# A change to a kernel

A Trainium2 kernel in raw Bass. Each change is traced through the code before it is run; then its result is given, and at the end why.

## The inputs

From the reference program:

~~~python
D_MODEL = 1024
BATCH = 1
SEQ = 256
DEPTH = 2
HEAD_DIM = 64
ROT_DIM = HEAD_DIM // 4
ROPE_THETA = 500000.0
NORM_EPS = 1e-6
NEG_INF = -1e30
MOBA_HEADS = 8
MOBA_BLOCK = 256
MOBA_TOPK = 3
MOBA_Q_CHUNK = 32
NSA_HEADS = 8
NSA_KV_HEADS = 2
NSA_GROUP = NSA_HEADS // NSA_KV_HEADS
NSA_CMP_LEN = 32
NSA_CMP_STRIDE = 16
NSA_CMP_HIDDEN = 256
NSA_SEL_BLOCK = 64
NSA_SEL_TOPK = 16
NSA_WINDOW = 512
NSA_Q_CHUNK = 32
NSA_FORCE = 1e4
DIFF_HEADS = 8
DIFF_QK_DIM = HEAD_DIM
DIFF_V_DIM = 2 * HEAD_DIM
DIFF_Q_CHUNK = 128
FFN_HIDDEN = -(-8 * D_MODEL // (3 * 256)) * 256
MOBA_W = MOBA_HEADS * HEAD_DIM
NSA_Q_W = NSA_HEADS * HEAD_DIM
NSA_KV_W = 3 * 2 * NSA_KV_HEADS * HEAD_DIM
NSA_GATE_W = 3 * NSA_HEADS
SPARSE_IN = 3 * MOBA_W + NSA_Q_W + NSA_KV_W + NSA_GATE_W
SPARSE_SPLITS = [MOBA_W, 2 * MOBA_W, 3 * MOBA_W, 3 * MOBA_W + NSA_Q_W, 3 * MOBA_W + NSA_Q_W + NSA_KV_W]
SPARSE_OUT = MOBA_W + NSA_Q_W
DIFF_OUT = DIFF_HEADS * DIFF_V_DIM
GRID_W = 64
CTX_LEN = 256
def setup_inputs(seed=0):
    out = dict(first_inputs(seed))
    for name, value in second_inputs(seed + 1).items():
        if name != "x":
            out[name + "_2"] = value
    return out
def setup_inputs(seed=0):
    import zlib
    import numpy as np
    out = dict(_drawn_inputs(seed))
    spreads = {}
    factors = {'attn_norm': 4.057,
     'moba_q_norm': 8.0,
     'moba_k_norm': 8.0,
     'nsa_q_norm': 8.0,
     'nsa_k_norm': 8.0,
     'nsa_cmp_pos': 7.296,
     'diff_q_norm': 8.0,
     'diff_k_norm': 8.0,
     'diff_out_norm': 5.885,
     'ctx_2': 4.216,
     'norm_g_2': 4.592,
     'pool_scale_2': 8.0,
     'attn_q_g_2': 28.529,
     'attn_k_g_2': 27.093,
     'final_g_2': 8.243}
    for name, (base, spread) in spreads.items():
        noise = np.random.default_rng([zlib.crc32(name.encode()), seed]).standard_normal(out[name].shape)
        drawn = base * np.exp(spread * noise) if base else spread * noise
        out[name] = __import__('jax').numpy.asarray(drawn.astype(out[name].dtype))
    for name, factor in factors.items():
        out[name] = (out[name] * factor).astype(out[name].dtype)
    return out
~~~

## The kernel

This version passes the check below. Parts that the changes do not touch are left out, as marked.

~~~python
from contextlib import ExitStack
import numpy as np
import concourse.bass as bass
from concourse import mybir
F32 = mybir.dt.float32
F32R = mybir.dt.float32r
BF16 = mybir.dt.bfloat16
I32 = mybir.dt.int32
ALU = mybir.AluOpType
ACT = mybir.ActivationFunctionType
AX = mybir.AxisListType.X
P = 128
D = 1024
S = 256
TT = S // P
# ... lines 16 to 18 left out
HD = 64
HD2 = 128
SP_IN = 2840
NCMP = 15
EPS = 1e-6
NEG = -1e30
# ... lines 25 to 37 left out
def shape_constants():
# ... lines 39 to 46 left out
    neg = np.full((P, 2, 16), NEG, np.float32)
    ok = np.zeros((P, 2, 16), np.float32)
    for t in range(TT):
        valid = (np.arange(NCMP) * 16 + 31)[None, :] <= (t * P + i)[:, None]
        neg[:, t, :NCMP] = np.where(valid, 0.0, NEG)
        ok[:, t, :NCMP] = valid
    put("cmp_neg", neg)
    put("cmp_ok", ok)
    half = HD2 // 2
    inv = (np.float32(10000.0) ** (-np.arange(0, half, 2, dtype=np.float32) / np.float32(half))).astype(np.float32)
# ... lines 57 to 64 left out
    put("sel1", np.tile((i % 32 == 1).astype(np.float32)[:, None], (1, P)))
    spread = np.zeros((P, P), np.float32)
    for n in range(NCMP):
        spread[n, n::16] = 1.0
# ... lines 69 to 75 stand in the diff
        for t in range(S):
            lo, hi = max(t - w // 2, 0), min(t + w - w // 2, S)
            pool[g, lo:hi, t] += np.float32(1.0) / np.float32(hi - lo)
            pool[g, t, t] -= 1.0
    pool = pool.reshape(4, TT, P, S).transpose(2, 0, 1, 3).reshape(P, 4 * TT * S)
    return c, np.ascontiguousarray(pool)
def build(nc, x, c, positions, ada_w, ada_b, attn_norm, ffn_norm, ffn_w_gate, ffn_w_up, ffn_w_down,
# ... lines 83 to 88 left out
    with stack:
# ... lines 90 to 92 left out
        def sem(name):
            if name not in sems:
                sems[name] = stack.enter_context(nc.semaphore(name))
            return sems[name]
# ... lines 97 to 136 left out
        gsig = sb("gsig", [P, TT, 24])
        kcs = sb("kcs", [P, 32])
        vcr = sb("vcr", [16, 2 * HD])
        w2k = sb("w2k", [P, 2, 2, HD])
        w2v = sb("w2v", [P, 2, HD])
        cmp_m = sb("cmp_m", [P, 16])
        ps = stack.enter_context(nc.psum_tensor("ps", [P, 8, 512], F32))
# ... lines 144 to 146 left out
        def wk(a, n):
            return work[:, a:a + n]
        ident = const("ident")
        D_BANKS = (4, 5, 6, 2)
        ADA_BANK = 7
        H_BANKS = (2, 0, 1, 3)
        T_BANKS = (6, 0, 1, 3)
        xn = wk(12288, 2048).rearrange("p (t n) -> p t n", t=TT)
        full = wk(14336, 2048).rearrange("p (k n) -> p k n", k=KT)
        hid = wk(0, 8192)
        final_g = wk(8192, D)
        r0 = wk(0, TT * SP_IN).rearrange("p (t n) -> p t n", t=TT)
        qt0 = wk(5680, 4608).rearrange("p (r n) -> p r n", r=18)
        cmp_s = wk(10288, 256).rearrange("p (t h n) -> p t h n", t=TT, h=8)
# ... lines 161 to 167 stand in the diff
        kvc = wk(0, 2048).rearrange("p (t n) -> p t n", t=TT)
        kvl = wk(2048, 2048).rearrange("p (t n) -> p t n", t=TT)
        q3 = wk(4096, 2048).rearrange("p (t n) -> p t n", t=TT)
        qt3 = wk(6144, 2048).rearrange("p (r n) -> p r n", r=8)
        kt3 = wk(8192, 2048).rearrange("p (r n) -> p r n", r=4)
# ... lines 173 to 175 left out
        def seg(name, kind, srcs, count, width=1024):
            base = segs[-1]["base"] + segs[-1]["count"] if segs else 0
            segs.append(dict(name=name, kind=kind, srcs=srcs, count=count, base=base, width=width))
# ... lines 179 to 191 left out
        for s_ in range(2):
# ... lines 193 to 206 left out
        def unit_parts(s_, i, dst):
            kind = s_["kind"]
            if s_["name"] == "out0" and i >= 2:
                half = [sp_w_out[0][512 + 256 * m + 128 * (i - 2):640 + 256 * m + 128 * (i - 2), :].rearrange("(k d) n -> d k n", d=HD) for m in range(2)]
# ... lines 211 to 220 left out
            if kind == "pair":
                at = (i // 2) * 256
                return [(dst, s_["srcs"][i % 2][:, :, at:at + 256])]
            at = i * 256
# ... lines 225 to 236 left out
        def lo_wait(eng, u, half):
            eng.wait_ge(lo_ready, 2 * u + 1 + half)
# ... lines 239 to 243 left out
        for s_ in segs:
# ... lines 245 to 254 left out
        EXTRA = []
# ... lines 256 to 297 left out
        for s_ in range(2):
# ... lines 299 to 310 left out
        PLACE = {item: at for at, item in enumerate(ORDER)}
# ... lines 312 to 315 left out
        def raw_view(kind, n):
            return wraw[:, PLACE[(kind, n)] % RAW_SLOTS, :]
        def raw_wait(eng, kind, n):
            at = PLACE[(kind, n)]
            eng.wait_ge(raw_full[at % RAW_SLOTS], RAW_COUNT[at])
        extra_used = sem("extra_used")
# ... lines 322 to 340 left out
        ROW_PANELS = [n for n, k_ in enumerate(PANEL_KIND) if k_ == "rows"]
# ... lines 342 to 347 left out
        def q_groups(stage):
# ... lines 349 to 353 left out
            k = [([src[:, t, h * P:(h + 1) * P] for src in (kvc, kvl) for t in range(TT)], kt3[:, h, :]) for h in range(4)]
            return q + k
        def sparse_source(r, t):
            if r < 8:
                return [r0[:, t, r * P:(r + 1) * P]]
            if 12 <= r < 14:
                at = (KS, KW)[r - 12]
                return [r0[:, t, at:at + P]]
# ... lines 362 to 368 stand in the diff
        def opens(i):
            return i < 4 or i % 2 == 0
        def closes(i):
            return i < 4 or i % 2 == 1
        class Att:
            pass
        def att(stage):
# ... lines 376 to 378 left out
            a.turned, a.pT, a.pv = sem(f"a{stage}_turned"), sem(f"a{stage}_pT"), sem(f"a{stage}_pv")
            a.taken, a.mixed = sem(f"a{stage}_taken"), sem(f"a{stage}_mixed")
            a.steps = {0: 12, 1: 8, 3: 8}[stage]
            a.width = 512 if stage == 3 else 384
            a.maps = 1 if stage == 1 else 2
# ... lines 384 to 391 stand in the diff
            a.pt = wk(base, 2 * a.maps * a.width).rearrange("p (b m n) -> p b m n", b=2, m=a.maps)
            a.scale = float(HD2 if stage == 3 else HD) ** -0.5
            return a
# ... lines 395 to 398 left out
        def heads_of(layer, n):
            if layer == 0:
# ... lines 401 to 404 left out
                return views, HD, [wk(7728 + 1024 * t, 1024) for t in range(TT)], gains[:, 0:2, :] if n == 0 else None, n
            if layer == 1:
                views = [r1[:, t, 1024 * n:1024 * n + 1024].rearrange("p (a b d) -> p a b d", a=1, b=16) for t in range(TT)]
                return views, HD, [wk(6144 + 2048 * t, 1024) for t in range(TT)], gains[:, 6 + n:7 + n, :], 5 + n
            rows, gn, nh = ((kvc, 1, 4), (q3, 0, 8), (kvl, 1, 4))[n]
            views = [rows[:, t, 0:nh * P].rearrange("p (a b d) -> p a b d", a=1, b=nh) for t in range(TT)]
            return views, HD2, [wk(6144 + 1024 * t, 1024) for t in range(TT)], gains2[:, gn:gn + 1, :], 14 + n
# ... lines 412 to 416 left out
        def _(sp):
# ... lines 418 to 430 left out
            def freed(kind, n):
                if kind == "w":
                    lo_wait(sp, n, 1)
                else:
                    sp.wait_ge(extra_used, n + 1)
            def unit_dma(u):
                s_ = seg_of(u)
                dst = raw_view("w", u)[:, 0:unit_width(s_)].rearrange("p (k n) -> p k n", k=unit_split(s_))
                for to, src in unit_parts(s_, u - s_["base"], dst):
                    sp.dma_start(to, src).then_inc(raw_full[PLACE[("w", u)] % RAW_SLOTS], 16)
            def extra_dma(r):
                kind, a, b = EXTRA[r]
                if kind == "ada":
                    src = adaw[a // 6][2 * b * P:(2 * b + 2) * P, :].rearrange("(k p) n -> p k n", p=P)[:, :, a % 6 * D:(a % 6 + 1) * D]
                    to = raw_view("a", r).rearrange("p (k n) -> p k n", k=2)
                else:
                    src = w1c[a][:, b * 8:(b + 1) * 8, :]
                    to = raw_view("a", r).rearrange("p (k e) -> p k e", k=8)
                sp.dma_start(to, src).then_inc(raw_full[PLACE[("a", r)] % RAW_SLOTS], 16)
            def small_loads():
                g = sem("gains_landed")
                rows = [moba_q_norm[0:1], moba_k_norm[0:1], nsa_q_norm[0:1], nsa_k_norm[0, 0:1], nsa_k_norm[0, 1:2],
                        nsa_k_norm[0, 2:3], diff_q_norm[0:1], diff_k_norm[0:1]]
                for n, row in enumerate(rows):
                    sp.dma_start(gains[:, n, :], row.to_broadcast([P, HD])).then_inc(g, 16)
                sp.dma_start(gains2[:, 0, :], attn_q_g_2[0:1].to_broadcast([P, HD2])).then_inc(g, 16)
                sp.dma_start(gains2[:, 1, :], attn_k_g_2[0:1].to_broadcast([P, HD2])).then_inc(g, 16)
                sp.dma_start(gain_o[:, :], diff_out_norm[0:1].to_broadcast([P, HD2])).then_inc(g, 16)
                for n in range(4):
                    sp.dma_start(lam_p[:, n, :], diff_lambda[0, n:n + 1].to_broadcast([P, HD])).then_inc(g, 16)
# ... lines 461 to 474 left out
            sp.dma_start(final_g, final_g_2.rearrange("(a n) -> a n", a=1).to_broadcast([P, D])).then_inc(sem("final_landed"), 16)
# ... lines 476 to 482 left out
        def _(act):
# ... lines 484 to 489 left out
            def link(ins):
                chained[0] += 1
                ins.then_inc(chain, 1)
                act.wait_ge(chain, chained[0])
            def split_half(u, h):
# ... lines 495 to 497 left out
                nc.scalar.activation(whi[:, u % SPLIT_SLOTS, part], raw_view("w", u)[:, part], ACT.Copy).then_inc(hi_ready, 1)
            def split_to(last):
                while split_next[0] <= min(last, UNITS - 1):
                    u = split_next[0]
                    split_next[0] += 1
                    raw_wait(act, "w", u)
# ... lines 504 to 514 left out
            def hidden_out(s_, i):
# ... lines 516 to 524 left out
                else:
# ... lines 526 to 530 left out
                    at = 512 * i
                    nc.scalar.activation(hid[:, at:at + 512], hbuf[:, b, :], ACT.Square).then_inc(hid_done, 1)
# ... lines 533 to 566 left out
            def sparse_turn(g):
                r, bank, _ = SPARSE_TURNS[g]
                act.wait_ge(sem("turned0"), g + 1)
                nc.scalar.activation(qt0[:, r:r + 2, :].rearrange("p a b -> p (a b)"), ps[:, bank, :], ACT.Copy).then_inc(sem("turn_act0"), 1)
            def panel_rows(rows, col, width):
                act.wait_ge(tile0_done, ROW_PANELS.index(panel_no[0]) + 1)
                for h in range(2):
                    w = min(512, width - 512 * h)
                    nc.scalar.activation(rows[:, 0, col + 512 * h:col + 512 * h + w], ps[:, D_BANKS[h], 0:w], ACT.Copy).then_inc(act_emptied, 1)
            def next_panel():
                panel_no[0] += 1
            def norm_rows():
# ... lines 579 to 602 left out
                if n < len(NORMS):
                    act.wait_ge(sem("rstd0"), n + 1)
                    for h in range(2):
                        cols = slice(512 * h, 512 * h + 512)
                        nc.scalar.activation(xn[:, 0, cols], res[:, strm, 0, cols], ACT.Identity, bias=0.0, scale=rstat[:, 0:1]).then_inc(sem("xn_ready0"), 1)
            def norm_columns():
                n = norm_no[0] - 1
                strm, l, f = NORMS[n]
                for b in (1, 2, 3):
# ... lines 612 to 614 left out
                    for k in (2 * b, 2 * b + 1):
                        shift = 0.0 if n in PLAIN else modT[:, l, strm, f, 0, k:k + 1]
                        ins = nc.scalar.activation(full[:, k, :], ps[:, T_BANKS[b], (k % 2) * S:(k % 2 + 1) * S], ACT.Identity,
                                                   bias=shift, scale=modA[:, l, strm, f, k:k + 1])
# ... lines 619 to 632 left out
            def turns(stage):
                for g, (_, dst) in enumerate(q_groups(stage)):
                    if g % 2 == 0:
                        act.wait_ge(sem(f"turned{stage}"), g + 1)
                        d = dst if len(dst.shape) == 2 else dst.rearrange("p a b -> p (a b)")
                        nc.scalar.activation(d, ps[:, g % 4, :], ACT.Copy).then_inc(sem(f"turn_act{stage}"), 1)
            def sparse_attention():
# ... lines 640 to 650 stand in the diff
                def copy_pt(i):
                    act.wait_ge(a.turned, i + 1)
                    if i >= 2:
                        act.wait_ge(a.pv, i - 1)
                    nc.scalar.activation(a.pt[:, i % 2, :, :], ps[:, 4:6, 0:a.width], ACT.Copy).then_inc(a.pT, 1)
# ... lines 656 to 658 left out
                for i in range(a.steps + a.lag + 1):
                    if i < a.steps:
                        exps(i)
                    if i == 2:
                        act.wait_ge(extra_used, 4 * CMP_AFTER + 4)
                        nc.scalar.activation(hide, ps[0:64, 6, 256:512], ACT.Exp, scale=-1.0).then_inc(sem("cmp_exp1"), 1)
                    if i == 6:
                        act.wait_ge(sem("cmp_shift"), 1)
                        nc.scalar.activation(cmp_s, cmp_s, ACT.Exp, scale=float(HD) ** -0.5).then_inc(sem("cmp_exp"), 1)
                    if a.lag <= i < a.steps + a.lag:
                        copy_pt(i - a.lag)
                    if i > a.lag and closes(i - a.lag - 1):
                        out_hi(i - a.lag - 1)
                    if i in (8, 9):
                        split_to(end_of("in0_2") + i - 7)
            def attention(stage):
                a = ATT[stage]
                def exps(i):
                    act.wait_ge(a.negmax, i + 1)
                    if i >= 2:
                        if stage == 1:
                            act.wait_ge(a.mixed, i - 1)
                        else:
                            act.wait_ge(a.turned, i - 1)
                    for m in range(2):
                        bank = 2 * (i % 2) + m
# ... lines 685 to 688 left out
                        for lo, hi, r in spans:
                            col = 4 * i + 2 * m + r if stage != 3 else 2 * i + m
                            bias = rowmax[:, i % 2, 2 * m + r:2 * m + r + 1] if stage != 3 else rowmax[:, i % 2, m:m + 1]
                            ins = nc.scalar.activation(a.p[:, i % 2, m, lo:hi], ps[:, bank, lo:hi], ACT.Exp, bias=bias,
                                                       scale=a.scale, accum_out=rowsum[:, col:col + 1])
                    ins.then_inc(a.exps, 1)
                def copy_pt(i):
                    act.wait_ge(a.turned, i + 1)
                    if i >= 2:
                        act.wait_ge(a.pv, i - 1)
                    if stage == 1:
                        src = ps[:, 4 + i % 2, 0:a.width]
                        dst = a.pt[:, i % 2, 0, :]
                    else:
                        src = ps[:, 4:6, 0:a.width]
                        dst = a.pt[:, i % 2, :, :]
                    nc.scalar.activation(dst, src, ACT.Copy).then_inc(a.pT, 1)
# ... lines 706 to 739 left out
            nc.scalar.activation(gsig[:, :, :], r0[:, :, NG:SP_IN], ACT.Exp, scale=-1.0).then_inc(sem("gsig_exp"), 1)
# ... lines 741 to 755 left out
            nc.scalar.activation(lam_s[:, 2:4], lam_s[:, 0:2], ACT.Exp).then_inc(sem("lam_exp"), 1)
# ... lines 757 to 799 left out
        def _(pool):
# ... lines 801 to 812 left out
            def pool_loads(name):
                lo_wait(pool, by_name[name]["base"] + by_name[name]["count"] - 1, 1)
                pool.dma_start(wk(0, 2048), pool_mats).then_inc(sem("pool_landed"), 16)
                pool.dma_start(wk(2048, D), pool_scale_2[0:1].to_broadcast([P, D])).then_inc(sem("pool_landed"), 16)
# ... lines 817 to 825 left out
        def _(dve):
# ... lines 827 to 840 left out
            def link(ins):
                need(put(ins))
            def vector_out(n=1):
                for _ in range(n):
                    g = vector_no[0]
                    vector_no[0] += 1
                    dve.wait_ge(extra_used, EXTRA.index(("ada", g, 3)) + 1)
                    dve.wait_ge(bias_landed[g % MOD_SLOTS], bias_count(g))
                    m = modrow[:, g % MOD_SLOTS, :]
                    nc.vector.tensor_tensor(m, ps[:, ADA_BANK, 0:256], m, ALU.add).then_inc(mod_rows, 1)
            def columns(l, f):
                dve.wait_ge(ada_turn, 2 * l + f + 1)
                for strm in range(2 if l >= 2 else 1):
                    src = ps[:, ADA_BANK, :].rearrange("p (w q j r) -> p w q j r", w=2, q=2, r=32)[:, :, :, :, strm]
                    for w in range(2):
                        dst = modT[:, l, strm, f, w, :].rearrange("p (j q) -> p q j", q=2)
# ... lines 857 to 878 left out
            def hidden_out(s_, i):
# ... lines 880 to 886 left out
                at = 512 * n
                nc.vector.tensor_tensor(hid[:, at:at + 512], ps[:, H_BANKS[i % 4], :], hbuf[:, n % 2, :], ALU.mult).then_inc(hid_done, 1)
# ... lines 889 to 915 left out
            def panel_rows(rows, col, width):
                dve.wait_ge(unit_done, panel_end[panel_no[0]])
                panel_no[0] += 1
                for h in range(2):
                    w = min(512, width - 512 * h)
                    nc.vector.tensor_copy(rows[:, 1, col + 512 * h:col + 512 * h + w], ps[:, D_BANKS[2 + h], 0:w]).then_inc(dve_emptied, 1)
            def half_sum(t):
# ... lines 923 to 925 left out
                nc.vector.tensor_scalar(root[:, 2 + t:3 + t], sums[:, n % 2, t, 0:1], EPS, None, ALU.add).then_inc(sem("half_sum"), 1)
            def residual(strm, follow=True):
# ... lines 928 to 940 left out
                for t in range(TT):
                    for h in range(2):
# ... lines 943 to 951 left out
                        nc.vector.tensor_tensor(res[:, strm, t, cols], res[:, strm, t, cols], tmp[:, t, cols], ALU.add).then_inc(sem("res_ready"), 1)
# ... lines 953 to 993 left out
            def norm_columns():
                n = norm_no[0] - 1
                strm, l, f = NORMS[n]
                if n in PLAIN:
                    s_ = (n - 4) // 2
                    dve.wait_ge(sem("pool_landed"), 32 * (s_ + 1))
                    for h in range(2):
                        dve.wait_ge(gate_psum, 2 * (4 + 2 * s_) + h + 1)
                        nc.vector.tensor_tensor(gate_b[:, 512 * h:512 * h + 512], ps[:, D_BANKS[h], :], wk(2048 + 512 * h, 512), ALU.mult).then_inc(sem("pool_gate"), 1)
                def modulated(k):
                    src = ps[:, T_BANKS[k // 2], (k % 2) * S:(k % 2 + 1) * S]
# ... lines 1005 to 1024 left out
            def head_norm(layer, h, parts):
                views, width, sq, g, _ = heads_of(layer, h)
# ... lines 1027 to 1041 left out
                for part in parts:
                    if part == 0:
                        dve.wait_ge(head_squares, TT * (HEADS.index((layer, h)) + 1))
# ... lines 1045 to 1056 left out
            def rotate(views, cos, sin, tmp, half):
                for v, c_, s_, z in zip(views, cos, sin, tmp):
                    a, b = v.shape[1], v.shape[2]
                    x1, x2 = v[:, :, :, 0:half], v[:, :, :, half:2 * half]
                    cb, sb_ = c_.to_broadcast([P, a, b, half]), s_.to_broadcast([P, a, b, half])
                    zz = [z[:, n * a * b * half:(n + 1) * a * b * half].rearrange("p (a b d) -> p a b d", a=a, b=b) for n in range(4)]
# ... lines 1063 to 1067 left out
                    ins = nc.vector.tensor_tensor(x2, zz[2], zz[3], ALU.add)
                link(ins)
            def turns(stage):
                for g, (_, dst) in enumerate(q_groups(stage)):
                    if g % 2 == 1:
                        dve.wait_ge(sem(f"turned{stage}"), g + 1)
                        d = dst if len(dst.shape) == 2 else dst.rearrange("p a b -> p (a b)")
                        nc.vector.tensor_copy(d, ps[:, g % 4, :]).then_inc(sem(f"turn_dve{stage}"), 1)
            def sparse_turn(g):
# ... lines 1077 to 1095 stand in the diff
                flat = cmp_s.rearrange("p t h n -> p (t h) n")
                if i == 2:
                    dve.wait_ge(sem("cmp_exp1"), 1)
                    link(nc.vector.tensor_scalar(hide, hide, 1.0, None, ALU.add))
                    link(nc.vector.reciprocal(hide, hide))
                    nc.vector.tensor_tensor(hidr, ps[0:64, 6, 256:512], hide, ALU.mult).then_inc(sem("cmp_silu"), 1)
                elif i == 3:
                    dve.wait_ge(sem("cmp_hidT"), 1)
# ... lines 1104 to 1120 stand in the diff
                    dve.wait_ge(sem("cmp_vrep"), 1)
                    nc.vector.tensor_tensor(vbd, ps[:, ADA_BANK, 0:128].rearrange("p (c x) -> p c x", c=1).to_broadcast([P, 4, P]),
                                            const("headmask").rearrange("p (j x) -> p j x", j=4), ALU.mult).then_inc(sem("cmp_vbd"), 1)
                    okm = const("cmp_ok").rearrange("p (t c n) -> p t c n", t=TT, c=1)
                    dve.wait_ge(sem("cmp_exp"), 1)
                    for t in range(TT):
                        ins = nc.vector.tensor_tensor(cmp_s[:, t], cmp_s[:, t], okm[:, t].to_broadcast([P, 8, 16]), ALU.mult)
                    link(ins)
# ... lines 1129 to 1136 stand in the diff
                    nc.vector.tensor_copy(cmp_T.rearrange("p (t n) -> p t n", t=TT), ps[:, ADA_BANK, 0:256].rearrange("p (t n) -> p t n", t=TT)).then_inc(sem("cmp_pT"), 1)
            def sparse_attention():
                a = ATT[0]
                def maxima(i):
# ... lines 1141 to 1147 left out
                    nc.vector.tensor_scalar(rowmax[:, i % 2, :], rowmax[:, i % 2, :], -a.scale, None, ALU.mult).then_inc(a.negmax, 1)
                def scale(i):
                    dve.wait_ge(a.exps, i + 1)
                    cf = coef[:, i % 2, :]
                    link(nc.vector.reciprocal(cf, rowsum[:, 4 * i:4 * i + 4]))
                    if i >= 4:
                        at = 8 * (1 + i % 2) + (i - 4) // 2
                        gs = gsig[:, :, at:at + 5:4].rearrange("p t m -> p m t")
# ... lines 1156 to 1162 stand in the diff
                    dve.wait_ge(sem("out_hi0"), k + 1)
                    nc.vector.tensor_tensor(hT_lo[:, k, :], ps[:, 6, 0:S], hT_hi[:, k, :].bitcast(F32), ALU.subtract).then_inc(sem("out_lo0"), 1)
                for i in range(a.steps + a.lag + 2):
                    if i in (10, 12):
                        vector_out()
# ... lines 1168 to 1177 stand in the diff
                        link(nc.vector.reciprocal(gsig[:, :, :], gsig[:, :, :]))
                    if i > a.lag + 1 and closes(i - a.lag - 2):
                        out_lo(i - a.lag - 2)
                    if 1 <= i <= a.steps:
                        scale(i - 1)
# ... lines 1183 to 1187 left out
            def attention(stage):
                a = ATT[stage]
                def maxima(i):
# ... lines 1191 to 1194 left out
                    if stage == 3:
                        link(nc.vector.tensor_reduce(rowmax[:, i % 2, 0:2], ps[:, b:b + 2, :], AX, ALU.max))
                        nc.vector.tensor_scalar(rowmax[:, i % 2, 0:2], rowmax[:, i % 2, 0:2], -a.scale, None, ALU.mult).then_inc(a.negmax, 1)
                    else:
# ... lines 1199 to 1201 left out
                        nc.vector.tensor_scalar(rowmax[:, i % 2, :], rowmax[:, i % 2, :], -a.scale, None, ALU.mult).then_inc(a.negmax, 1)
                def mix(i):
                    dve.wait_ge(a.exps, i + 1)
                    if i >= 2:
                        dve.wait_ge(a.turned, i - 1)
                    cf = coef[:, i % 2, :]
# ... lines 1208 to 1216 left out
                def take(i):
# ... lines 1218 to 1225 left out
                    else:
                        cf = coef[:, i % 2, 0:2]
                        link(nc.vector.reciprocal(cf, rowsum[:, 2 * i:2 * i + 2]))
                        nc.vector.tensor_tensor(q3[:, :, i * P:(i + 1) * P], ps[:, 6, 0:256].rearrange("p (t d) -> p t d", t=TT),
                                                cf.rearrange("p (t c) -> p t c", c=1).to_broadcast([P, TT, P]), ALU.mult).then_inc(a.taken, 1)
# ... lines 1231 to 1239 left out
                dve.wait_ge(a.taken, a.steps)
# ... lines 1241 to 1271 left out
            for part in (c1, c2, c3):
                link(nc.vector.scalar_tensor_tensor(out=trig_t[:, :, :, :], in0=rev, scalar=-part, in1=trig_t[:, :, :, :], op0=ALU.mult, op1=ALU.add))
            link(nc.vector.tensor_scalar(trig_t[:, 0, :, :], trig_t[:, 0, :, :], TWO_PI / 4, None, ALU.add))
# ... lines 1275 to 1283 left out
            rot0 = [wk(9776 + 512 * t, 512) for t in range(TT)]
# ... lines 1285 to 1288 left out
                views = head_norm(0, n, parts)
                if 3 in parts:
                    rotate([v[:, :, :, 0:16] for v in views], cosv, sinv, rot0, 8)
                    nc.vector.memset(mark[:, 1:2], 0.0).then_inc(sem("heads0"), 1)
# ... lines 1293 to 1299 stand in the diff
                    if i == 0:
                        heads0(0, (3,))
                    heads0(1, (i,))
                    if i == 2:
                        for g in TURNED_BY["dve"][:2]:
# ... lines 1305 to 1320 left out
            rot1 = [wk(10240 + 1024 * t, 1024) for t in range(TT)]
# ... lines 1322 to 1336 left out
            nc.vector.tensor_reduce(lam_s[:, 0:2], lt, AX, ALU.add).then_inc(sem("lam_sum"), 1)
# ... lines 1338 to 1377 left out
            def heads3(n, parts):
                views = head_norm(3, n, parts)
                if n > 0 and 3 in parts:
                    nh = views[0].shape[2]
                    rows = q3 if n == 1 else kvl
# ... lines 1383 to 1414 left out
        def _(pe):
            mm = nc.tensor.matmul
            extra_no = [0]
# ... lines 1418 to 1426 left out
            def fed_wait(k):
                if fed[0] is not None and k in fed[0][2]:
                    if k == 1 and fed[0][3] is not None:
                        fed[0][3]()
                    pe.wait_ge(fed[0][0], fed[0][1] + fed[0][2].index(k) + 1)
# ... lines 1432 to 1434 left out
            def vector_units(n=1):
                for _ in range(n):
# ... lines 1437 to 1444 left out
                    raw_wait(pe, "a", r)
# ... lines 1446 to 1450 left out
                    ins.then_inc(extra_used, 1)
            def columns(l, f):
                g = 6 * l + 3 * f
                assert EXTRA[extra_no[0] - 1] in (("ada", EXTRA[extra_no[0] - 1][1], 3), ("cmp", 1, 1))
                pe.wait_ge(mod_rows, sum(1 for e in EXTRA[:extra_no[0]] if e[0] == "ada" and e[2] == 3))
# ... lines 1456 to 1461 left out
            def unit_wait(u, half):
                lo_wait(pe, u, half)
# ... lines 1464 to 1479 left out
            def row_segment(name, hook=None):
# ... lines 1481 to 1484 left out
                for i in range(4):
                    u = s_["base"] + i
                    res_kind = PANEL_KIND[n] == "res"
                    for t, h, kk in BY_TILE if i == 0 or i == 3 and not res_kind else BY_QUARTER if i == 3 else BY_K:
                        k = 2 * i + kk
                        if t == 0 and h == 0:
                            fed_wait(k)
                            unit_wait(u, kk)
# ... lines 1493 to 1540 left out
            def down_segment(name):
# ... lines 1542 to 1551 left out
                def unit(i):
# ... lines 1553 to 1556 left out
                    for t, h, kk in BY_QUARTER if last else BY_K:
                        if t == 0 and h == 0:
                            unit_wait(u, kk)
# ... lines 1560 to 1613 left out
            def turns(stage):
                for g, (srcs, _) in enumerate(q_groups(stage)):
# ... lines 1616 to 1620 left out
                    ins.then_inc(sem(f"turned{stage}"), 1)
# ... lines 1622 to 1624 left out
            def attention(stage):
                a = ATT[stage]
                def operands(i, m):
                    lo, hi = 64 * m, 64 * m + 64
# ... lines 1629 to 1645 left out
                def turn(i):
                    pe.wait_ge(a.mixed if stage == 1 else a.exps, i + 1)
                    if stage == 1:
                        if i >= 2:
                            pe.wait_ge(a.pT, i - 1)
                        maps = [(4 + i % 2, a.mix[:, i % 2, 0, :])]
                    else:
                        if i >= 1:
                            pe.wait_ge(a.pT, i)
                        maps = [(4 + m, a.p[:, i % 2, m, :]) for m in range(2)]
                    for bank, src in maps:
                        for b in range(a.width // P):
                            ins = nc.tensor.transpose(ps[:, bank, b * P:(b + 1) * P], src[:, b * P:(b + 1) * P], ident)
                    ins.then_inc(a.turned, 1)
                def values(i):
# ... lines 1661 to 1669 left out
                    else:
                        for m in range(a.maps):
# ... lines 1672 to 1677 left out
                            ins = mm(o[:, w:2 * w], pt[:, 256:384], v[0], start=False, stop=True)
                    ins.then_inc(a.pv, 1)
                pe.wait_ge(*gate_out[0])
                for i in range(a.steps + a.lag + 1):
                    if i < a.steps:
# ... lines 1683 to 1685 left out
                    if a.lag <= i < a.steps + a.lag:
                        turn(i - a.lag)
                    if i > a.lag:
                        values(i - a.lag - 1)
                pe.wait_ge(a.taken, a.steps)
            def sparse_turn(g):
                r, bank, _ = SPARSE_TURNS[g]
                if g == 3:
                    pe.wait_ge(sem("turn_act0"), 1)
                for n in range(2):
                    for t in range(TT):
                        at = n * S + t * P
                        srcs = sparse_source(r + n, t)
                        w = P // len(srcs)
                        for m, src in enumerate(srcs):
# ... lines 1701 to 1724 stand in the diff
                        ins = nc.tensor.transpose(ps[:, ADA_BANK, 64 * e:64 + 64 * e], hidr[:, e * P:(e + 1) * P], ident[0:64, 0:64])
                    ins.then_inc(sem("cmp_hidT"), 1)
                elif i == 4:
                    pe.wait_ge(sem("cmp_hidT_sb"), 1)
                    hidT = hbuf[:, 0, 0:128].rearrange("p (k n) -> p k n", k=2)
                    for e in range(2):
                        mm(ps[:, ADA_BANK, 128:158], w2k[:, e, :, :].rearrange("p u d -> p (u d)"), hidT[:, e, 0:30], start=(e == 0), stop=(e == 1))
                    for g in range(2):
                        for e in range(2):
                            ins = mm(ps[0:NCMP, ADA_BANK, 256 + 64 * g:320 + 64 * g], hidT[:, e, 32 + g * NCMP:32 + (g + 1) * NCMP], w2v[:, e, :],
# ... lines 1735 to 1753 stand in the diff
                    bank7[0] = (sem("cmp_pT"), 1)
                    for t in range(TT):
                        ins = nc.tensor.transpose(ps[:, ADA_BANK, t * P:(t + 1) * P], cmp_s[:, t].rearrange("p h n -> p (h n)"), ident)
                    ins.then_inc(sem("cmp_turned"), 1)
            def sparse_attention():
                a = ATT[0]
                def operands(i, m):
                    lo, hi = 64 * m, 64 * m + 64
                    if i < 4:
                        q, k, v = qt0[lo:hi, i, :], qt0[lo:hi, 4 + i, :], MV + (2 * i + m) * HD
                    else:
                        q, k, v = qt0[lo:hi, 8 + (i - 4) // 2, :], qt0[lo:hi, 12 + i % 2, :], (VS, VW)[i % 2] + m * HD
                    return q, k, [r0[:, t, v:v + HD] for t in range(TT)]
                def scores(i):
# ... lines 1768 to 1771 left out
                    for m in range(2):
                        mm(ps[:, banks[m], 0:384].rearrange("p (b n) -> p b n", b=3)[:, 0:3:2, :], ident_r[:, :], causal_r[:, :].rearrange("p (b n) -> p b n", b=2),
                           start=True, stop=False, skip_group_check=True)
                    for m in range(2):
                        mm(ps[:, banks[m], 0:128], ops[m][0][:, 0:128], ops[m][1][:, 0:128], start=False, stop=True, skip_group_check=True)
                    for m in range(2):
                        ins = mm(ps[:, banks[m], 128:384], ops[m][0][:, 128:256], ops[m][1][:, 0:256], start=False, stop=True, skip_group_check=True)
                    ins.then_inc(a.scores, 1)
                def turn(i):
                    pe.wait_ge(a.scaled, i + 1)
                    if i >= 1:
# ... lines 1783 to 1789 stand in the diff
                    k = pair_of(i)
                    if opens(i) and k > 0:
                        pe.wait_ge(sem("out_lo0"), k)
                    ops = [operands(i, m) for m in range(2)]
                    for m in range(2):
                        mm(ps[64 * m:64 * m + 64, 6, 0:256], ops[m][2][0], a.pt[:, i % 2, m, 0:256], start=opens(i), stop=False, skip_group_check=True)
                    for m in range(2):
                        ins = mm(ps[64 * m:64 * m + 64, 6, 128:256], ops[m][2][1], a.pt[:, i % 2, m, 256:384], start=False, stop=i < 4, skip_group_check=True)
                    if i >= 4 and closes(i):
# ... lines 1799 to 1802 left out
                        ins = mm(ps[:, 6, 0:256], hbuf[:, 1, j * P:(j + 1) * P], cmp_T, start=False, stop=True, skip_group_check=True)
                    ins.then_inc(a.pv, 1)
                pe.wait_ge(sem("turn_act0"), 2)
                pe.wait_ge(sem("turn_dve0"), 2)
                for i in range(a.steps + a.lag + 1):
                    if i < a.steps:
                        scores(i)
                    if i == 0:
                        for t in range(TT):
                            emptied(panel_no[0], t)
                        pe.wait_ge(sem("heads0"), 2)
                        for g in range(4, len(SPARSE_TURNS)):
# ... lines 1815 to 1827 stand in the diff
            def out_turn(stage):
                rows = out_rows[stage]
                for b in range(4):
                    if stage == 1:
                        pe.wait_ge(sem("rows1"), b + 1)
                    for k in (2 * b, 2 * b + 1):
                        for t in range(TT):
                            ins = nc.tensor.transpose(ps[:, H_BANKS[b], (k % 2) * S + t * P:(k % 2) * S + (t + 1) * P], rows[:, t, k * P:(k + 1) * P], ident)
# ... lines 1836 to 1838 left out
            nc.tensor.transpose(ps[:, 0, 0:P], params[:, :], ident).then_inc(sem("param_psum"), 1)
# ... lines 1840 to 1944 left out
~~~

## The check

Each version is built for the chip and then run in the instruction-level simulator with its race detector on. The run must end, and the outputs must be finite and agree with the reference within bounds. A version can fail by a data race, a semaphore race, a deadlock, NaN or inf, wrong values, a read of memory that it has not written, or a refusal by the build. The simulator fills memory that was never written with NaN and refuses most reads of bytes that still belong to an earlier tile.

## Change 1, to the kernel above

~~~diff
--- before.py
+++ after.py
@@ -69,7 +69,7 @@
     put("spread", spread)
     hm = np.zeros((P, 8, 64), np.float32)
     for h in range(8):
-        hm[h * 16:h * 16 + NCMP, 2 * (h % 4) + h // 4] = 1.0
+        hm[h * 16:h * 16 + NCMP, h] = 1.0
     put("headmask", hm)
     pool = np.zeros((4, S, S), np.float32)
     for g, w in enumerate(POOL_WINDOWS):
@@ -161,7 +161,7 @@
         cmp_T = wk(10544, 256)
         hidr = work[0:64, 10800:11056]
         hide = work[0:64, 11056:11312]
-        blk = wk(15360, 1024).rearrange("p (s k n) -> p s k n", s=2, k=16)
+        blk = wk(0, 1024).rearrange("p (s k n) -> p s k n", s=2, k=16)
         KC, KS, KW, VC, MV, VS, VW, NG = 1536, 1664, 1792, 1920, 2048, 2560, 2688, 2816
         r1 = wk(0, TT * 3072).rearrange("p (t n) -> p t n", t=TT)
         qt1 = wk(6144, 4096).rearrange("p (r n) -> p r n", r=16)
@@ -362,7 +362,7 @@
             starts = (1024 + HD * (r - 8), 1280 + HD * (r - 8)) if r < 12 else ((KC, VC)[(r - 14) // 2] + HD * (r % 2),) * 2
             return [r0[:, t, at:at + HD] for at in starts]
         SPARSE_TURNS = [(0, 0, "act"), (2, 1, "dve"), (4, 3, "act"), (6, 0, "dve"),
-                        (14, 3, "act"), (16, 4, "dve"), (12, 5, "act"), (8, 6, "dve"), (10, 2, "act")]
+                        (14, 4, "blocks"), (16, 5, "blocks"), (12, 3, "act"), (8, 6, "dve"), (10, 2, "act")]
         TURNED_BY = {e: [g for g, s_ in enumerate(SPARSE_TURNS) if s_[2] == e] for e in ("act", "dve")}
         def pair_of(i):
             return i if i < 4 else 4 + (i - 4) // 2
@@ -384,8 +384,9 @@
             a.lag = 1 if stage == 3 else 2
             a.scaled = sem(f"a{stage}_scaled")
             base = {0: 12288, 1: 10240, 3: 10240}[stage]
-            a.p = wk(base, 4 * a.width).rearrange("p (b m n) -> p b m n", b=2, m=2)
-            base += 4 * a.width
+            a.depth = 3 if stage == 0 else 2
+            a.p = wk(base, 2 * a.depth * a.width).rearrange("p (b m n) -> p b m n", b=a.depth, m=2)
+            base += 2 * a.depth * a.width
             if stage == 1:
                 a.mix = wk(base, 2 * a.width).rearrange("p (b m n) -> p b m n", b=2, m=1)
                 base += 2 * a.width
@@ -640,11 +641,11 @@
                 a = ATT[0]
                 def exps(i):
                     act.wait_ge(a.negmax, i + 1)
-                    if i >= 2:
-                        act.wait_ge(a.turned, i - 1)
+                    if i >= a.depth:
+                        act.wait_ge(a.turned, i - a.depth + 1)
                     for m in range(2):
                         for lo, hi, r in ((0, 128, 0), (128, 384, 1)):
-                            ins = nc.scalar.activation(a.p[:, i % 2, m, lo:hi], ps[:, 2 * (i % 2) + m, lo:hi], ACT.Exp, scale=a.scale,
+                            ins = nc.scalar.activation(a.p[:, i % a.depth, m, lo:hi], ps[:, 2 * (i % 2) + m, lo:hi], ACT.Exp, scale=a.scale,
                                                        bias=rowmax[:, i % 2, 2 * m + r:2 * m + r + 1],
                                                        accum_out=rowsum[:, 4 * i + 2 * m + r:4 * i + 2 * m + r + 1])
                     ins.then_inc(a.exps, 1)
@@ -1077,19 +1078,17 @@
                 r, bank, _ = SPARSE_TURNS[g]
                 dve.wait_ge(sem("turned0"), g + 1)
                 nc.vector.tensor_copy(qt0[:, r:r + 2, :].rearrange("p a b -> p (a b)"), ps[:, bank, :]).then_inc(sem("turn_dve0"), 1)
+                if g == 3:
+                    nc.vector.memset(blk[:, :, :, 30:32], 0.0)
             def compression_blocks():
-                dve.wait_ge(sem("turn_act0"), TURNED_BY["act"].index(4) + 1)
-                dve.wait_ge(sem("turn_dve0"), TURNED_BY["dve"].index(5) + 1)
                 posT = paramT[:, 64:96].rearrange("p (s k c e) -> p s k c e", s=2, c=1, e=1)
                 for s_ in range(2):
-                    for half in range(2):
-                        lo, hi = 64 * half, 64 * half + 64
-                        src = qt0[lo:hi, 14 + 2 * s_:16 + 2 * s_, :].rearrange("p g (n k a) -> p k g n a", k=8, a=2)
-                        for kh in range(2):
-                            dst = blk[lo:hi, s_, 8 * kh:8 * kh + 8, 0:30].rearrange("p k (g n) -> p k g n", g=2)
-                            ins = nc.vector.tensor_tensor(dst, src[:, :, :, kh:kh + NCMP, half],
-                                                          posT[lo:hi, s_, 8 * kh:8 * kh + 8].to_broadcast([64, 8, 2, NCMP]), ALU.add)
-                ins.then_inc(sem("cmp_blocks"), 1)
+                    dve.wait_ge(sem("turned0"), 5 + s_)
+                    src = ps[:, 4 + s_, :].rearrange("p (g n k a) -> p k g n a", g=2, k=8, a=2)
+                    for kh in range(2):
+                        dst = blk[:, s_, 8 * kh:8 * kh + 8, 0:30].rearrange("p k (g n) -> p k g n", g=2)
+                        nc.vector.tensor_tensor(dst, src[:, :, :, kh:kh + NCMP, 0],
+                                                posT[:, s_, 8 * kh:8 * kh + 8].to_broadcast([P, 8, 2, NCMP]), ALU.add).then_inc(sem("cmp_blocks"), 1)
             def compression(i):
                 hidT = hbuf[:, 0, 0:128].rearrange("p (k n) -> p k n", k=2)
                 vbd = hbuf[:, 1, :].rearrange("p (j x) -> p j x", j=4)
@@ -1104,17 +1103,14 @@
                     nc.vector.tensor_copy(hidT, ps[:, ADA_BANK, 0:128].rearrange("p (k n) -> p k n", k=2)).then_inc(sem("cmp_hidT_sb"), 1)
                 elif i == 4:
                     dve.wait_ge(sem("cmp_kv"), 1)
-                    nc.vector.tensor_copy(kcs[:, 0:30], ps[:, ADA_BANK, 128:158])
-                    nc.vector.tensor_copy(vcr[0:NCMP, :], ps[0:NCMP, ADA_BANK, 256:384]).then_inc(sem("cmp_kv_sb"), 1)
-                    link(nc.vector.memset(cmp_s, NEG))
+                    for m in range(2):
+                        rows = slice(64 * m, 64 * m + 64)
+                        nc.vector.tensor_copy(kcs[rows, 16 * m:16 * m + NCMP], ps[rows, ADA_BANK, 128 + NCMP * m:128 + NCMP * (m + 1)]).then_inc(sem("cmp_k_sb"), 1)
+                    nc.vector.tensor_copy(vcr[0:NCMP, :], ps[0:NCMP, ADA_BANK, 256:384]).then_inc(sem("cmp_v_sb"), 1)
                 elif i == 5:
-                    dve.wait_ge(sem("cmp_scores"), 2)
+                    dve.wait_ge(sem("cmp_scores"), 1)
                     neg = const("cmp_neg").rearrange("p (t c n) -> p t c n", t=TT, c=1)
-                    for t in range(TT):
-                        for m in range(2):
-                            ins = nc.vector.tensor_tensor(cmp_s[:, t, 4 * m:4 * m + 4, 0:NCMP], ps[:, ADA_BANK, 128 * t + 64 * m:128 * t + 64 * m + 64].rearrange("p (h n) -> p h n", h=4)[:, :, 0:NCMP],
-                                                          neg[:, t, :, 0:NCMP].to_broadcast([P, 4, NCMP]), ALU.add)
-                    link(ins)
+                    link(nc.vector.tensor_tensor(cmp_s, ps[:, ADA_BANK, 0:256].rearrange("p (t h n) -> p t h n", t=TT, h=8), neg.to_broadcast([P, TT, 8, 16]), ALU.add))
                     link(nc.vector.tensor_reduce(cmp_m[:, :], flat, AX, ALU.max))
                     nc.vector.tensor_tensor(flat, flat, cmp_m[:, :].rearrange("p (h c) -> p h c", c=1).to_broadcast([P, 16, 16]), ALU.subtract).then_inc(sem("cmp_shift"), 1)
                 elif i == 6:
@@ -1129,8 +1125,8 @@
                     link(nc.vector.tensor_reduce(cmp_m[:, :], flat, AX, ALU.add))
                     link(nc.vector.tensor_scalar(cmp_m[:, :], cmp_m[:, :], 0.5, None, ALU.max))
                     link(nc.vector.reciprocal(cmp_m[:, :], cmp_m[:, :]))
-                    link(nc.vector.tensor_tensor(cmp_m[:, :].rearrange("p (t h) -> p t h", t=TT), cmp_m[:, :].rearrange("p (t h) -> p t h", t=TT),
-                                                 gsig[:, :, 0:8], ALU.mult))
+                    by_pair = cmp_m[:, :].rearrange("p (t j g) -> p t j g", t=TT, j=4)
+                    link(nc.vector.tensor_tensor(by_pair, by_pair, gsig[:, :, 0:8].rearrange("p t (g j) -> p t j g", g=2), ALU.mult))
                     nc.vector.tensor_tensor(flat, flat, cmp_m[:, :].rearrange("p (h c) -> p h c", c=1).to_broadcast([P, 16, 16]), ALU.mult).then_inc(sem("cmp_p"), 1)
                 elif i == 7:
                     dve.wait_ge(sem("cmp_turned"), 1)
@@ -1156,7 +1152,7 @@
                         link(nc.vector.tensor_tensor(cf.rearrange("p (m t) -> p m t", m=2), cf.rearrange("p (m t) -> p m t", m=2), gs, ALU.mult))
                     for m in range(2):
                         for lo, hi, r in ((0, 128, 0), (128, 384, 1)):
-                            ins = nc.vector.tensor_scalar(a.p[:, i % 2, m, lo:hi], a.p[:, i % 2, m, lo:hi], cf[:, 2 * m + r:2 * m + r + 1], None, ALU.mult)
+                            ins = nc.vector.tensor_scalar(a.p[:, i % a.depth, m, lo:hi], a.p[:, i % a.depth, m, lo:hi], cf[:, 2 * m + r:2 * m + r + 1], None, ALU.mult)
                     ins.then_inc(a.scaled, 1)
                 def out_lo(i):
                     k = pair_of(i)
@@ -1168,10 +1164,9 @@
                     if i < a.steps:
                         maxima(i)
                     if i == 0:
+                        compression_blocks()
                         for g in TURNED_BY["dve"][2:]:
                             sparse_turn(g)
-                            if g == 5:
-                                compression_blocks()
                         vector_out()
                         dve.wait_ge(sem("gsig_exp"), 1)
                         link(nc.vector.tensor_scalar(gsig[:, :, :], gsig[:, :, :], 1.0, None, ALU.add))
@@ -1293,7 +1288,7 @@
             def panel_work(n, i):
                 if n == 0:
                     if i == 3:
-                        nc.vector.memset(blk[:, :, :, 30:32], 0.0)
+                        nc.vector.memset(kcs[:, :], 0.0)
                 elif n == 1:
                     heads0(0, range(i, min(i + 1, 3)))
                 else:
@@ -1701,24 +1696,26 @@
                             if w == P:
                                 ins = nc.tensor.transpose(ps[:, bank, at:at + P], src, ident)
                             else:
-                                ins = mm(ps[m * w:(m + 1) * w, bank, at:at + P], src, ident, start=True, stop=True)
+                                odd = int(r >= 14 and m == 1)
+                                skip = int(odd and t == 0)
+                                ins = mm(ps[m * w:(m + 1) * w, bank, at - odd + skip:at - odd + P], src, ident[:, skip:P], start=True, stop=True)
                 ins.then_inc(sem("turned0"), 1)
             def compression(i):
-                if i == 1:
-                    pe.wait_ge(sem("cmp_blocks"), 1)
-                    for h in range(2):
-                        r = extra_no[0]
-                        extra_no[0] += 2
+                if i in (1, 2):
+                    h = i - 1
+                    pe.wait_ge(sem("cmp_blocks"), 4)
+                    r = extra_no[0]
+                    extra_no[0] += 2
+                    for s_ in range(2):
+                        assert EXTRA[r + s_] == ("cmp", s_, h)
+                        raw_wait(pe, "a", r + s_)
+                    for kk in range(8):
+                        k = 8 * h + kk
                         for s_ in range(2):
-                            assert EXTRA[r + s_] == ("cmp", s_, h)
-                            raw_wait(pe, "a", r + s_)
-                        for kk in range(8):
-                            k = 8 * h + kk
-                            for s_ in range(2):
-                                ins = mm(ps[32 * s_:32 * s_ + 32, 6, 256:512], blk[:, s_, k, :], raw_view("a", r + s_)[:, kk * 256:(kk + 1) * 256],
-                                         start=(k == 0), stop=(k == 15))
-                                if kk == 7:
-                                    ins.then_inc(extra_used, 1)
+                            ins = mm(ps[32 * s_:32 * s_ + 32, 6, 256:512], blk[:, s_, k, :], raw_view("a", r + s_)[:, kk * 256:(kk + 1) * 256],
+                                     start=(k == 0), stop=(k == 15), skip_group_check=True)
+                            if kk == 7:
+                                ins.then_inc(extra_used, 1)
                 elif i == 3:
                     pe.wait_ge(sem("cmp_silu"), 1)
                     for e in range(2):
@@ -1735,19 +1732,15 @@
                                      start=(e == 0), stop=(e == 1))
                     ins.then_inc(sem("cmp_kv"), 1)
                 elif i == 5:
-                    pe.wait_ge(sem("cmp_kv_sb"), 1)
-                    for m in range(2):
-                        lo = 64 * m
-                        for t in range(TT):
-                            for j in range(4):
-                                at = 128 * t + 64 * m + 16 * j
-                                if (m, t, j) == (1, 0, 0):
-                                    pe.wait_ge(sem("cmp_scores"), 1)
-                                ins = mm(ps[:, ADA_BANK, at:at + NCMP], qt0[lo:lo + 64, 8 + j, t * P:(t + 1) * P], kcs[lo:lo + 64, m * NCMP:(m + 1) * NCMP],
-                                         start=True, stop=True)
-                        ins.then_inc(sem("cmp_scores"), 1)
+                    pe.wait_ge(sem("cmp_k_sb"), 2)
+                    for t in range(TT):
+                        for j in range(4):
+                            at = 128 * t + 32 * j
+                            ins = mm(ps[:, ADA_BANK, at:at + 32], qt0[:, 8 + j, t * P:(t + 1) * P], kcs[:, :], start=True, stop=True)
+                    ins.then_inc(sem("cmp_scores"), 1)
                 elif i == 6:
                     pe.wait_ge(sem("cmp_shift"), 1)
+                    pe.wait_ge(sem("cmp_v_sb"), 1)
                     mm(ps[:, ADA_BANK, 0:128], const("spread")[0:NCMP, :], vcr[0:NCMP, :], start=True, stop=True).then_inc(sem("cmp_vrep"), 1)
                 elif i == 7:
                     pe.wait_ge(sem("cmp_p"), 1)
@@ -1783,7 +1776,7 @@
                         pe.wait_ge(a.pT, i)
                     for m in range(2):
                         for b in range(3):
-                            ins = nc.tensor.transpose(ps[:, 4 + m, b * P:(b + 1) * P], a.p[:, i % 2, m, b * P:(b + 1) * P], ident)
+                            ins = nc.tensor.transpose(ps[:, 4 + m, b * P:(b + 1) * P], a.p[:, i % a.depth, m, b * P:(b + 1) * P], ident)
                     ins.then_inc(a.turned, 1)
                 def values(i):
                     pe.wait_ge(a.pT, i + 1)
@@ -1815,13 +1808,13 @@
                             sparse_turn(g)
                         pe.wait_ge(sem("turn_act0"), len(TURNED_BY["act"]))
                         pe.wait_ge(sem("turn_dve0"), len(TURNED_BY["dve"]))
+                    if a.lag <= i < a.steps + a.lag:
+                        turn(i - a.lag)
                     compression(i)
                     if 8 <= i <= 11:
                         vector_units(2)
                     if i == 13:
                         columns(0, 1)
-                    if a.lag <= i < a.steps + a.lag:
-                        turn(i - a.lag)
                     if i > a.lag:
                         values(i - a.lag - 1)
                 fed[0] = (sem("out_lo0"), 0, tuple(range(KT)), None)
~~~

### Trace

1. The diff, in order.
 - `headmask`: head h now sits in column h.
 - `blk` moves from `work` 15360 to 0, onto `r0`.
 - `SPARSE_TURNS`: g=4, 5 go to banks 4, 5, owner "blocks"; g=6 goes to bank 3.
 - Stage 0 `a.p` gets `a.depth` 3, which shifts `a.pt`.
 - `exps`, `scale` and `turn` use `i % a.depth`.
 - DVE `sparse_turn(3)` gains the `blk` memset.
 - `compression_blocks` reads PSUM banks 4, 5 and increments `cmp_blocks` four times.
 - DVE i=4: `cmp_kv_sb` becomes `cmp_k_sb` (two increments) and `cmp_v_sb`; the `cmp_s` memset goes.
 - DVE i=5: one add over `[P,2,8,16]`; i=6: gate reordered.
 - DVE i=0: blocks come before the remaining turns; `panel_work` zeroes `kcs`.
 - PE: shifted odd-half transposes, compression split over i=1, 2, eight score matmuls in bank 7, and `turn` before `compression`.

2. `headmask` and head order. The scores write `at = 128*t + 32*j`, 32 wide, with `qt0[:, 8+j]` holding head j in rows 0-63 and head 4+j in rows 64-127. Columns 0-15 of a block are therefore group 0, columns 16-31 group 1, so the flat index is h=2j+g. The old mask mapped head 4g+j to column 2j+g; the new index already is 2j+g, hence `h`. The gate `"p t (g j) -> p t j g"` with g=2 takes gate 4g+j to (j,g). The three agree.

3. `blk` over `r0`. It covers `work` 0..1023, which is `r0[:, 0, 0:1024]`. Its readers on PE are turns g=0..3 (r=0..7, columns r*128). The memset in `sparse_turn(3)` follows `dve.wait_ge(sem("turned0"), g + 1)`, that is 4, so all four turns are complete. Later turns start at column 1024 or above. The blocks are written later on the same engine. Closed.

4. `a.p` depth. Size 6*384=2304 gives 12288..14592; `a.pt` takes 1536 more, to 16128, below the 16384 that `full` already reaches. Does slot 2 (13824..14592) hit `full` k=0 while it is still in use? `exps(2)` waits `negmax` 3, which needs scores issued after the panels on in-order PE. Slots: exps(3) writes slot 0 after `turned >= 1`; exps(4) slot 1 after 2; exps(11) slot 2 after 9, the turn of step 8. Correct.

5. Turn banks. The "act" list is [0,2,6,8] and the "dve" list [1,3,7]; PE waits for lengths 4 and 3. Bank 3 is reused at g=6 after `turn_act0` 2, waited before the loop. Banks 4, 5 follow `emptied`. Could `turn(0)` overwrite them before DVE reads? It is at i=2, and `pe.wait_ge(sem("cmp_blocks"), 4)` is at i=1. That wait closes it.

6. Shifted transposes. For m=1, n=0: t=0 writes columns 0..126 with tokens 1..127; t=1 has at=128 and writes 127..254 with tokens 128..255. For n=1 the columns are 256..382 and 383..510. Columns 255 and 511 are unwritten in the upper half. The reader picks a=0, even columns only, last 254 and 510. Column c of a group in the upper half is token c+1, the odd token, as the old `half` index gave. `turned0` 5 and 6 match g=4 and g=5. DVE has one PSUM input, legal.

7. Split compression. k=0..7 at i=1 and 8..15 at i=2, `start` only at k=0. Between them come `scores(2)` on banks 0, 1 and `turn(0)` on banks 4, 5. Bank 6 is next opened by `values(0)` at i=3, after `cmp_silu` is waited in `compression(3)`. The written-bits survive. ACT at i=2 waits for `extra_used` +4; PE reaches that after `turn(0)`, needing only scaled 1 from DVE i=1. No cycle: `copy_pt(0)` follows and feeds `turn(1)` at i=3.

8. `kcs`. The memset zeroes all 32 columns; group m fills rows 64m.. at columns 16m..16m+14. Columns 15 and 31 are zero, so the scores there are 0 and `cmp_neg` column 15 gives -1e30. The removed `cmp_s` memset is thus covered. `cmp_scores` is now one increment and one wait of 1.

9. The split semaphore on bank 7. DVE at i=4 runs the `kcs` copy m=0 (`cmp_k_sb` 1), the `kcs` copy m=1 (`cmp_k_sb` 2), then `nc.vector.tensor_copy(vcr[0:NCMP, :], ps[0:NCMP, ADA_BANK, 256:384])` with `cmp_v_sb`. PE at i=5 does `pe.wait_ge(sem("cmp_k_sb"), 2)` and then writes `ps[:, ADA_BANK, at:at + 32]`, columns 0..255, all 128 partitions. Is the `vcr` read finished by then? The bytes are disjoint (256..383 against 0..255), but it is the same 2 KiB bank, and partitions 0-14 lie in quadrant 0, which the matmuls write. `cmp_v_sb` is awaited only in `compression(6)`.

10. Does another wait order them? PE before that point at i=5 has `scores(5)` and `turn(3)`, needing `scaled` 4 and `pT` 3. `scaled` 4 comes from `scale(3)`, in DVE iteration 4. In the DVE loop all printed lines up to `scale(i - 1)` contain no compression call, so it falls in the omitted lines after it; `scaled` 4 is therefore issued before the `vcr` copy. `pT` 3 rests on `turn(2)` and older scaling. The wait lines of `scores` are left out, but `maxima(5)` itself needs `scores(5)`, and exps up to 4 need `negmax` and `turned` counts issued before that copy. Nothing printed orders the `vcr` read before the first score matmul. Before the change, `cmp_kv_sb` was on the `vcr` copy, and so covered it.

11. The Trainium skill's PSUM page says TensorE writing and VectorE reading one bank × quadrant together collide even at disjoint columns, and that the guard must be by bank rather than address. The second `cmp_k_sb` increment meets PE's wait while the `vcr` copy is still next on DVE, so the overlap is possible.

12. Remaining places. `cmp_v_sb` guards the `vcr` data read at i=6. The i=6 write into bank 7 follows `cmp_shift`, after the DVE reads of the scores. `bank7[0]` at i=7 is unchanged.

13. Weighing: layout, slots, counts and values all hold. One fault stands, the unordered TensorE write and VectorE read in bank 7 between `cmp_k_sb` 2 and the end of the `vcr` copy. The doubt is whether the detector works by bank when the bytes are disjoint. The forecast is a PSUM bank conflict reported as a race.

Verdict before the run: it fails with a data race (chance of passing: 25 in 100).

### Result

The version failed with a data race.

~~~text
PsumBankConflict: PSUM bank conflict (core 0): PE WRITE(ps) and the earlier DVE READ(ps) both use PSUM bank 7, partitions 0-31, and nothing orders them: the earlier instruction is DVE instruction #200 and engine PE is only synchronized with DVE instructions through #199.
Prior Instruction I-3290 : DVE TensorCopy out=[dt.float32@vcr_set:[[128, 15], [1, 128]]] in=[dt.float32@ps_set+3840:[[4096, 15], [1, 128]]]  update:S[cmp_v_sb]++1
Current Instruction I-6499 :  PE Matmult wait:S[cmp_k_sb]>=2 out=[dt.float32@ps_set+3584:[[4096, 128], [1, 32]]] in=[dt.float32@kcs_set:[[32, 128], [1, 32]], dt.float32@work_set+7728:[[16384, 128], [1, 128]]] start_tensor_calc=True stop_tensor_calc=True tile_size=(128, 128) tile_position=(0, 0) 
~~~

## Trying a fix

Step 9 found this fault. DVE #200, I-3290, is its `vcr` copy out of bank 7; I-6499 is a score matmul held only by `cmp_k_sb` 2, which reaches #199. The matmuls must wait for `cmp_v_sb` too, so that wait moves up from i=6.

~~~diff
--- before.py
+++ after.py
@@ -1734,4 +1734,5 @@
                 elif i == 5:
                     pe.wait_ge(sem("cmp_k_sb"), 2)
+                    pe.wait_ge(sem("cmp_v_sb"), 1)
                     for t in range(TT):
                         for j in range(4):
@@ -1741,5 +1742,4 @@
                 elif i == 6:
                     pe.wait_ge(sem("cmp_shift"), 1)
-                    pe.wait_ge(sem("cmp_v_sb"), 1)
                     mm(ps[:, ADA_BANK, 0:128], const("spread")[0:NCMP, :], vcr[0:NCMP, :], start=True, stop=True).then_inc(sem("cmp_vrep"), 1)
                 elif i == 7:
~~~

PE now starts the scores only after both `kcs` copies and the `vcr` copy, so no DVE read of bank 7 remains open. The i=6 matmul follows in PE order and stays covered. The `vcr` copy needs only `cmp_kv`, signalled by PE at i=4, so no cycle arises, and no count changes. The remaining risk is a second fault later in the kernel, such as in the shifted transposes' values; it looks small. Chance of passing: 88 in 100.

The patched version passed the check.

The run confirms that PE's wait on `cmp_v_sb` before the score matmuls removes the conflict, and that no second fault stood behind it in the check; the patched version was not run on a chip. The patch cures the fault. It gives up only the overlap of the `vcr` copy with those matmuls, which was the hazard. Placing the `vcr` copy before the second `kcs` copy, whose `cmp_k_sb` increment PE awaits, should also serve by DVE order, but that was not run.

## Why change 1 failed

The rule, from the Trainium skill's PSUM page: a TensorE write and a VectorE read of one bank and quadrant must be ordered, even at disjoint columns. Before the change, one increment on the last of the bank's reads, `cmp_kv_sb`, did this. No run on a chip is shown, but by that page an overlap raises `PSUM_COLLISION` and mostly gives the reader wrong data, so a chip would meet this fault whenever the two overlap in time.

The trace in hindsight. The forecast before the first run was right. Steps 9 to 11 decided it, and they hold: they set the `cmp_k_sb` wait beside the later `vcr` copy and applied the bank × quadrant rule.

The result settles step 13's doubt, "whether the detector works by bank when the bytes are disjoint": it does.

Step 10 placed the DVE compression call in left-out lines and did not see the waits of `scores`; the message confirms that nothing there ordered the pair. Step 4's order of scores after the panels, and step 5's `emptied`, also rest on left-out lines.

To carry over. When one semaphore on the last of several PSUM reads is split into two, check that the next TensorE write to that bank waits for every read of the bank × quadrant, not only for the data its matmul consumes.
